# A change to a kernel

A Trainium2 kernel in raw Bass. Each change is traced through the code before it is run; then its result is given, and at the end why.

## The inputs

From the reference program:

~~~python
D_MODEL = 1024
BATCH = 1
SEQ = 512
DEPTH = 2
N_MIXERS = 2
MIX_WIDTH = D_MODEL
X_WIDTH = D_MODEL // 4
N_X_HEADS = 4
X_HEAD_DIM = X_WIDTH // N_X_HEADS
SEQ_MIX_WIDTH = MIX_WIDTH - X_WIDTH
LIN_HEAD_DIM = 128
N_LIN_HEADS = SEQ_MIX_WIDTH // LIN_HEAD_DIM
CONV_WIDTH = 4
CHUNK = 64
SB_HEAD_DIM = 64
N_SB_HEADS = SEQ_MIX_WIDTH // SB_HEAD_DIM
SB_BLOCK = 128
N_MEM = 256
D_FF = 4 * D_MODEL
EPS = 1e-6
N_A_LAYERS = (DEPTH + 1) // 2
N_B_LAYERS = DEPTH // 2
IN_A = 4 * SEQ_MIX_WIDTH + 2 * N_LIN_HEADS + X_WIDTH
IN_B = 3 * SEQ_MIX_WIDTH + X_WIDTH
DEPTH_2 = 1
MEM_LEN = 256
POOL_WIDTH = D_MODEL // 2
POOL_WINDOWS = (2, 4, 8, 16)
POOL_GROUPS = len(POOL_WINDOWS)
POOL_GROUP_WIDTH = POOL_WIDTH // POOL_GROUPS
DIFF_HEADS = 4
DIFF_HEAD_DIM = 64
DIFF_V_DIM = 2 * DIFF_HEAD_DIM
Q_WIDTH = DIFF_HEADS * 2 * DIFF_HEAD_DIM
ATTN_WIDTH = DIFF_HEADS * DIFF_V_DIM
MIX_WIDTH_2 = POOL_WIDTH + ATTN_WIDTH
Q_BLOCK = 128
ROPE_THETA = 10000.0
CROSS_HEADS = 4
NORM_EPS = 1e-6
def setup_inputs(seed=0):
    out = dict(first_inputs(seed))
    for name, value in second_inputs(seed + 1).items():
        if name != "x":
            out[name + "_2"] = value
    return out
def setup_inputs(seed=0):
    import zlib
    import numpy as np
    out = dict(_drawn_inputs(seed))
    spreads = {}
    factors = {'mem_norm': 3.485,
     'dt_bias_a': 8.0,
     'g_mix_2': 8.0,
     'pool_scale_2': 8.0,
     'lambda_q1_2': 8.0,
     'lambda_k1_2': 8.0,
     'lambda_q2_2': 4.113,
     'lambda_k2_2': 8.0,
     'g_subln_2': 34.511,
     'g_cross_2': 8.0,
     'g_mem_2': 8.0,
     'g_mlp_2': 16.411,
     'g_final_2': 8.03}
    for name, (base, spread) in spreads.items():
        noise = np.random.default_rng([zlib.crc32(name.encode()), seed]).standard_normal(out[name].shape)
        drawn = base * np.exp(spread * noise) if base else spread * noise
        out[name] = jnp.asarray(drawn.astype(out[name].dtype))
    for name, factor in factors.items():
        out[name] = (out[name] * factor).astype(out[name].dtype)
    return out
~~~

## The kernel

This version passes the check below. Parts that the changes do not touch are left out, as marked.

~~~python
import numpy as np
import concourse.bass as bass
from concourse import mybir
from contextlib import ExitStack
F32 = mybir.dt.float32
F32R = mybir.dt.float32r
ALU = mybir.AluOpType
ACT = mybir.ActivationFunctionType
AX = mybir.AxisListType
P = 128
S = 512
D = 1024
KD = D // P
# ... lines 14 to 19 left out
UC = 256
# ... lines 21 to 31 left out
U0, NU, KIND = {}, {}, []
for _name, _n, _kind in PHASES:
    U0[_name], NU[_name] = len(KIND), _n
# ... lines 35 to 37 left out
R0 = {name: u - KEY_UNITS * (u > KEYS) for name, u in U0.items()}
del KIND[KEYS:KEYS + KEY_UNITS]
RING = len(KIND)
EMPTIED = {k: [2 * KIND[:u].count(k) for u in range(RING + 1)] for k in ("act", "dve")}
SPLITS = ["mem", "A.in", "A.mix", "A.mlp", "B.in", "B.mix", "B.mlp", "C.in", "mem2", "C.mix", "C.cross", "C.att", "C.mlp"]
# ... lines 43 to 63 left out
SB_ALL = 1280
# ... lines 65 to 70 left out
emptied_act emptied_dve eps first0 first1 first2 first3 gate_silu gated gc_mm hh hi hi0 hl kb kq_mm kr_mm kv_t kv_tr l2sq
l2ss lam lam_act lo load0 load1 lo0 lt lv_p lv_x lv_y lv_yc ma_exp ma_max ma_nm ma_o ma_out ma_p
ma_pt ma_ri ma_s ma_tr mem2_in mem_in0 mem_in1 mem_in2 mem_in3 mixed o_mm ob_mm late_in ors ort osq oss out_dma
out_ready ow par_in gains_in pool_mm pool_s pool_z qd rcnt_in rk rope_cos rope_done rope_in
df_b rows_in rows_tr rq rs rsc rv sb_z sb_half sb_keep sb_beta sb_first sb_scan sb_w sb_t sb_at sb_o
# ... lines 76 to 80 left out
def program(nc, ws, xt_in, memt_in, memt2_in, par_in, con_in, rope_in, rcnt_in, out):
    ctx = ExitStack()
    with ctx:
        def sb(name, shape, dt=F32, scope=ctx, align=32):
            return scope.enter_context(nc.sbuf_tensor(name, shape, dt, align_bytes=align))
        sems = {}
        for name in SEMAPHORES.split():
# ... lines 88 to 113 left out
        HL = sb("HL", [P, KD, S], F32R, align=2048)
        HH = sb("HH", [P, KD, S], F32R)
        XT = sb("XT", [P, KD, S])
        STG = [sb(f"STG{i}", [P, KD, UC]) for i in range(2)]
        WH = [sb(f"WH{i}", [P, KD, UC], F32R) for i in range(2)]
        WL = [sb(f"WL{i}", [P, KD, UC], F32R) for i in range(2)]
# ... lines 120 to 133 left out
        PS = ctx.enter_context(nc.psum_tensor("PS", [P, 8, 512], F32))
# ... lines 135 to 148 left out
        with ExitStack() as sc:
# ... lines 150 to 162 left out
            TMP = [[sb(f"TMP{i}_{j}", [P, S], scope=sc) for j in range(3)] for i in range(2)]
# ... lines 164 to 177 left out
        with ExitStack() as sc:
# ... lines 179 to 183 left out
            KEEP0 = sb("KEEP0", [P, SB_ALL + 4], scope=sc)
            ABUF = sb("ABUF", [P, SB_ALL], scope=sc)
# ... lines 186 to 201 left out
        YF = Y[:, :, :].rearrange("p k n -> p (k n)")
# ... lines 203 to 209 left out
        KEEP = [KEEP0[:, 0:SB_ALL + 1], YF[:, SB_ALL:2 * SB_ALL + 1]]
        BETA = [YF[:, 0:SB_ALL], YF[:, 2 * SB_ALL + 4:3 * SB_ALL + 4]]
        AWT = ABUF
        FIRST = SQ[:, :, :].rearrange("p k n -> p (k n)")[:, 0:513]
        DP0 = [YF[:, 0:SB_ALL], HIGH_END[:, 0:SB_ALL]]
        DP1 = LOW_END[:, 0:SB_ALL]
        HEAD_SQ = [t[:, SB_ALL:SB_ALL + S] for t in (YF, HIGH_END, LOW_END)] + [SQ[:, 3, :]]
# ... lines 217 to 222 left out
        KEY_WL = [KEY_WL0, HL[:, 4:8, :].rearrange("p a (c n) -> p (a c) n", c=2)]
# ... lines 224 to 242 left out
        ROWS_HI = YF[0:64, 0:384]
# ... lines 244 to 263 left out
        def segments(name):
            u, n = R0[name], NU[name]
# ... lines 266 to 287 left out
            return DF_OFF[b] + (0 if c == 0 else 256 if b == 1 else 1536)
        def sums_done(n):
            return SUMS.index(n) + 1
        def bcast_done(n):
            return NORMS.index(n) + 1
        def copies_done(n):
            return sum(1 for x in NORMS[:bcast_done(n)] if x not in POSTS)
        def split_done(q, k):
            return 8 * SPLITS.index(q) + k + 1
        def added(m):
# ... lines 298 to 303 stand in the diff
        KEY_FIRST, KEY_EARLY = 2, 3
        PAIRED = ("A.mlp", "B.qk", "B.mlp", "C.u")
        VIDX = {"C.v": 0}
# ... lines 307 to 313 stand in the diff
        SB_SCORES, SB_TURNED = 2048, 0
        SB_PARTS = ((0, 512), (512, SB_ALL))
        SB_OUT = (7, 3)
        SB_ROWS = (((3, 512), (0, 128)), ((2, 384), (1, 256)))
        def row_at(c, h, x):
            wide, narrow = SB_ROWS[c][0][1], SB_ROWS[c][1][1]
            return (0, wide)[x] if h == 0 else (wide + 2 * narrow, wide + narrow)[x]
        def sb_at(c, h, t, j):
            return row_at(c, h, 0 if t == SB_ROWS[c][0][0] else 1) + j * P
        block = ctx.enter_context(nc.Block())
        @block.sync
        def _(sp):
# ... lines 326 to 330 left out
            sp.wait_ge(sems["lo"], 1)
            sp.dma_start(STG[0][:, :, :].rearrange("p k n -> p (k n)"), ws[2]).then_inc(sems["load0"], 16)
            sp.dma_start(CON[:, :], con_in).then_inc(sems["const_in"], 16)
            sp.wait_ge(sems["lo"], 2)
# ... lines 335 to 337 left out
            for first, end, skip in ((2, KEYS // 2, 0), (KEYS // 2, RING // 2, KEY_UNITS)):
                with sp.Fori(first, end) as i:
                    for j in range(2):
                        sp.wait_ge(sems["lo"], lin(j - 1, 2, i))
# ... lines 342 to 349 left out
        def _(pool):
# ... lines 351 to 368 left out
            def split_lo(u):
                place = PAIRED.index([name for name in PAIRED if R0[name] + 1 == u][0])
                pool.wait_ge(sems["hi0"], KD // 2 + 1 + place)
                pool.wait_ge(sems["lo"], u)
                pool.tensor_tensor(WL[u % 2][:, 0:4, :], STG[u % 2][:, 0:4, :], WH[u % 2][:, 0:4, :].bitcast(F32), ALU.subtract)
                pool.wait_ge(sems["hi"], u + 1)
                pool.tensor_tensor(WL[u % 2][:, 4:8, :], STG[u % 2][:, 4:8, :], WH[u % 2][:, 4:8, :].bitcast(F32), ALU.subtract)\
                    .then_inc(sems["lo"], 1)
# ... lines 377 to 379 left out
            def load_keys(r):
# ... lines 381 to 383 left out
                if r % 2 == 0:
                    mix = "AB"[r // 2] + ".mix"
                    pool.wait_ge(sems["hh"], split_done(mix, KD - 1))
                    pool.wait_ge(sems["hl"], split_done(mix, KD - 1))
# ... lines 388 to 400 left out
            def level_masks(g):
                for lv in range(6):
                    for e in range(3):
                        if lv == 0:
                            pool.wait_ge(sems["lt"], 3 * g + e + 1)
                        elif lv == 2:
                            pool.wait_ge(sems["lv_x"], 18 * g + e + 1)
                        elif lv > 2:
# ... lines 409 to 467 left out
        def _(pe):
            I_ = con("ident")
            def mm(o, l, r, start, stop, **kw):
                return pe.matmul(o, l, r, start=start, stop=stop, **kw)
            def sum_tokens(name, nt=NB, between=None):
# ... lines 473 to 484 left out
                if between:
                    between()
# ... lines 487 to 501 left out
            def product(u, i, step, xh, xl, split=None, between=None, tiles=2, ready="hl", halfway=None, beside=None,
                        order=range(KD), behind=None):
                s = u % 2
                pe.wait_ge(sems["lo"], lin(u + 1, step, i))
                def step_k(j, k, n):
                    bank = PS[:, 2 * s + j, :]
                    wh, wl = WH[s][:, k, j * P:(j + 1) * P], WL[s][:, k, j * P:(j + 1) * P]
                    mm(bank, wh, xh[:, k, :], n == 0, False)
                    mm(bank, wh, xl[:, k, :], False, False)
                    return mm(bank, wl, xh[:, k, :], False, n == KD - 1)
                if split is not None:
                    wait_bank(u, 0, i, step)
                    wait_bank(u, 1, i, step)
                    for n, k in enumerate(order):
                        if halfway and n == KD // 2:
                            halfway()
                        pe.wait_ge(sems[ready], split(n))
                        for j in range(2):
                            last = step_k(j, k, n)
                            if n == KD - 1:
                                last.then_inc(sems["tile"], 1)
                        if behind:
                            behind(n)
                    return
                for j in range(tiles):
                    wait_bank(u, j, i, step)
                    for k in range(KD):
                        last = step_k(j, k, k)
                        if beside and k < KD - 1:
                            beside(8 * j + k)
                    last.then_inc(sems["tile"], 3 - tiles)
                    if between and j == 0:
                        between()
                    if beside:
                        beside(8 * j + KD - 1)
            def projection(name, split=None, norm=None, after=None, halfway=None, order=range(KD), behind=None, x=(HH, HL)):
                def fn(u, i, step):
                    r = u - R0[name]
                    first = r == 0 and i is None
                    if first and name in PAIRED:
                        return product_pair(u, split)
                    if first and name == "C.out":
                        return out_between_heads(u, last_apply)
                    if r == 1 and name in PAIRED:
                        return
                    product(u, i, step, x[0], x[1],
                            split=(lambda k: split_done(split, k)) if first and split else None,
                            between=(lambda: spread_tokens(norm)) if norm and r == 1 and i is None else None,
                            tiles=1 if name == "A.bg" else 2, halfway=halfway if first else None, order=order,
                            behind=behind if first else None)
                    if norm and first:
                        sum_tokens(norm)
                    if after and r:
                        after(r - 1)
                run_phase(pe, name, fn)
                if after:
                    after(NU[name] - 1)
            def product_pair(u, q):
                pe.wait_ge(sems["lo"], u + 1)
# ... lines 561 to 563 left out
                def of_hi(v, j, k):
                    bank = PS[:, 2 * (v % 2) + j, :]
                    wh, wl = WH[v % 2][:, k, j * P:(j + 1) * P], WL[v % 2][:, k, j * P:(j + 1) * P]
                    mm(bank, wh, HH[:, k, :], k == 0, False)
                    mm(bank, wl, HH[:, k, :], False, False)
                def of_lo(v, j, k):
                    bank = PS[:, 2 * (v % 2) + j, :]
                    last = mm(bank, WH[v % 2][:, k, j * P:(j + 1) * P], HL[:, k, :], False, k == KD - 1)
                    if k == KD - 1:
                        last.then_inc(sems["tile"], 1)
                for k in range(KD):
                    pe.wait_ge(sems["hh"], split_done(q, k))
                    of_hi(u, 0, k)
                    of_hi(u, 1, k)
                    if k == 0:
                        pe.wait_ge(sems["lo"], u + 2)
                    of_hi(u + 1, k % 2, k // 2)
                    pe.wait_ge(sems["hl"], split_done(q, k))
# ... lines 582 to 591 left out
            def memory_rows(u, xh, xl, split=None):
                s = u % 2
                if u == 0:
                    for k in range(KD):
                        if k < KD - 2:
                            pe.wait_ge(sems["lo0"], k // 2 + 1)
                        else:
                            pe.wait_ge(sems["lo"], 1)
                        pe.wait_ge(sems["hl"], split_done(split, k))
                        for t in range(MB):
                            bank = early_bank(0, t)
                            xs = slice(t * P, (t + 1) * P)
                            mm(bank, xh[:, k, xs], WH[0][:, k, :], k == 0, False)
                            mm(bank, xl[:, k, xs], WH[0][:, k, :], False, False)
                            last = mm(bank, xh[:, k, xs], WL[0][:, k, :], False, k == KD - 1)
# ... lines 607 to 612 left out
                else:
                    pe.wait_ge(sems["lo"], u + 1)
                for t in range(MB):
# ... lines 616 to 619 left out
                    for k in range(KD):
                        if split is not None and t == 0:
                            pe.wait_ge(sems["hl"], split_done(split, k))
                        if u == 1 and (t, k) == (0, 4):
                            pe.wait_ge(sems["lo"], 2)
                        mm(bank, xh[:, k, xs], WH[s][:, k, :], k == 0, False)
                        mm(bank, xl[:, k, xs], WH[s][:, k, :], False, False)
                        last = mm(bank, xh[:, k, xs], WL[s][:, k, :], False, k == KD - 1)
                    last.then_inc(sems["tile"], 1)
            def value_rows(u, beside):
                s, r = u % 2, u - R0["B.v"]
                pe.wait_ge(sems["lo"], u + 1)
                for t in range(NB):
# ... lines 633 to 635 left out
                    elif t % 2 == 0 and p < 3:
                        pe.wait_ge(sems["emptied_dve"], emptied("dve", R0["B.memq"], p - 1))
                    elif t % 2 == 0 and p < 5:
                        pe.wait_ge(sems["emptied_act"], emptied("act", R0["B.v"] + (p - 3) // 2, (p - 3) % 2))
                    elif t % 2 == 0:
# ... lines 641 to 643 left out
                    for k in range(KD):
                        mm(bank, HH[:, k, xs], WH[s][:, k, :], k == 0, False)
                        mm(bank, HL[:, k, xs], WH[s][:, k, :], False, False)
                        last = mm(bank, HH[:, k, xs], WL[s][:, k, :], False, k == KD - 1)
# ... lines 648 to 650 left out
            def memory_beside(a, q, k, v, places, ready):
# ... lines 652 to 661 left out
                def turn(i):
                    pe.wait_ge(sems["ma_p"], 8 * a + i + 1)
                    if i % 2:
                        pe.wait_ge(sems["ma_pt"], 8 * a + i)
                    elif i:
                        pe.wait_ge(sems["ma_out"], 4 * a + i // 2)
                    for b in range(2):
                        for m in range(MB):
                            last = pe.transpose(PS[:, tbank, m * MEM + b * P:m * MEM + (b + 1) * P],
                                                HALF[i % 2][:, b * MEM + m * P:b * MEM + (m + 1) * P], I_)
                    last.then_inc(sems["ma_tr"], 1)
# ... lines 673 to 681 left out
                def step(n):
                    for i in range(8):
                        if n == places["every"] * i + places["scores"]:
                            scores(i)
                        if n == places["every"] * i + places["turn"]:
                            turn(i)
# ... lines 688 to 690 left out
            def cross_attention(q, k, v):
# ... lines 692 to 703 left out
                def turn(h):
                    e = h % 2
                    pe.wait_ge(sems["ma_p"], 16 + h + 1)
                    for b in range(NB):
                        for m in range(MB):
                            last = pe.transpose(PS[:, head_bank(h) + m, b * P:(b + 1) * P],
                                                PROB[e][:, b * MEM + m * P:b * MEM + (m + 1) * P], I_)
                    last.then_inc(sems["ma_tr"], 1)
# ... lines 712 to 720 left out
                for h in range(4):
                    if h + 2 < 4:
                        scores(h + 2)
                    turn(h)
# ... lines 725 to 739 left out
            def mlp(L):
# ... lines 741 to 746 left out
                for r in range(2 if name in PAIRED else 0, n4):
                    product(ub + r, None, 0, xh, xl, split=(lambda k: split_done(name, k)) if r == 0 else None,
                            between=(lambda: spread_tokens(name)) if r == 1 else None)
                    if r == 0:
                        sum_tokens(name)
                with pe.Fori(0, QUARTERS - 1) as q:
                    for r in range(n4):
                        product(ub + 4 + r, q, 8, uh, ul, ready="ul",
                                split=(lambda k: lin(32 * L + k + 1, 8, q)) if r == 0 else None)
                    for r in range(n4):
                        product(ub + 8 + r, q, 8, xh, xl)
                for r in range(n4):
                    product(ub + 28 + r, None, 0, uh, ul, ready="ul",
                            split=(lambda k: 32 * L + 24 + k + 1) if r == 0 else None)
            def memory_keys(r, n0, n1):
                wl, last = KEY_WL[r % 2], None
                for n in range(n0, n1):
# ... lines 764 to 767 left out
                    last = mm(out, wl[:, k, c], KXH[:, k, :], False, k == KD - 1)
                return last
            def finish_post(name):
# ... lines 771 to 777 left out
                sum_tokens(name, between=first_keys)
# ... lines 779 to 787 left out
            def delta_net():
# ... lines 789 to 838 left out
                def invert(g, between, behind):
                    for lv in range(1, 6):
# ... lines 841 to 844 left out
                        between(lv)
# ... lines 846 to 983 left out
                    last = pe.transpose(PS[:, bank, b * P:(b + 1) * P], NRM[:, 1, c:c + 1].to_broadcast([P, P]), I_)
                last.then_inc(sems["ob_mm"], 1)
            def norms_beside(n):
                if n == 0:
                    pe.wait_ge(sems["t1"], 3)
                    norm_sums(1, 4)
                if n == 1:
                    norm_rows(3, 3)
                    norm_rows(4, 4)
# ... lines 993 to 998 stand in the diff
                    wh, wl = WH[v % 2][:, k, j * P:(j + 1) * P], WL[v % 2][:, k, j * P:(j + 1) * P]
                    mm(bank, wh, HH[:, k, :], n == 0, False)
                    mm(bank, wh, HL[:, k, :], False, False)
                    last = mm(bank, wl, HH[:, k, :], False, n == KD - 1)
                    if n == KD - 1:
                        last.then_inc(sems["tile"], 1)
                pe.wait_ge(sems["lo"], u + 2)
                for n in range(KD):
                    pe.wait_ge(sems["hl"], split_done("A.mix", n))
# ... lines 1008 to 1013 left out
                for v in range(u + 2, u + NU["A.out"]):
                    product(v, None, 0, HH, HL)
            def stick_scores(n):
                g, c = n // 2, n % 2
                if n:
                    pe.wait_ge(sems["sb_beta"], n)
                for h, bank in ((0, 1), (1, 2), (0, 0), (1, 1)):
                    if (h, bank) == (1, 1):
                        pe.wait_ge(sems["sb_half"], n + 1)
                    hs = slice(64 * h, 64 * h + 64)
                    for x, (t, w) in enumerate(SB_ROWS[c]):
                        o = row_at(c, h, x)
                        a, b = max(o, 512 * bank), min(o + w, 512 * bank + 512)
                        if a < b:
                            last = mm(PSF[:, SB_SCORES + a:SB_SCORES + b], QB[hs, g, t * P:(t + 1) * P], KB[hs, g, a - o:b - o],
                                      True, True, skip_group_check=True)
# ... lines 1030 to 1038 stand in the diff
                        else:
                            pe.wait_ge(sems["emptied_act"], emptied("act", R0["B.v"] + 2, 0))
                        for o in range(*SB_PARTS[h], P):
                            last = pe.transpose(PSF[:, SB_TURNED + o:SB_TURNED + o + P], BETA[n % 2][:, o:o + P], I_)
                        last.then_inc(sems["sb_t"], 1)
                def apply(n):
                    g, c = n // 2, n % 2
                    pe.wait_ge(sems["sb_at"], 2 * n + 2)
                    if n == 2:
                        pe.wait_ge(sems["emptied_act"], emptied("act", R0["B.v"] + 2, 1))
                    if c == 0 and g >= 2:
                        pe.wait_ge(sems["hl"], split_done("B.mix", g))
                    for i, (t, j) in enumerate(SB_BLOCKS[c]):
                        for h in range(2):
                            o = sb_at(c, h, t, j)
                            last = mm(PS[64 * h:64 * h + 64, SB_OUT[g % 2], t * P:(t + 1) * P], VB[:, g, j, 64 * h:64 * h + 64],
# ... lines 1055 to 1066 stand in the diff
                        pe.wait_ge(sems["df_exp"], 8 * h)
                    for c, b in ((0, 1), (1, 3), (0, 3), (1, 2), (0, 2), (1, 0), (0, 0), (1, 1)):
                        if b == 1 and c:
                            pe.wait_ge(sems["df_b"], h + 1)
                        last = mm(PSF[:, score_at(c, b):score_at(c, b) + DF_WID[b]], QC[64 * c:64 * c + 64, h, b * P:(b + 1) * P],
                                  KC[64 * c:64 * c + 64, h, 0:DF_WID[b]], True, True)
                        if b == 1:
                            last.then_inc(sems["df_s" if c else "df_b"], 1)
                def pooled(g):
                    pe.wait_ge(sems["pool_z"], g + 1)
# ... lines 1077 to 1079 left out
                def memory_part(r, t):
# ... lines 1081 to 1083 left out
                    if t == 0:
                        pe.wait_ge(sems["lo"], u + 1)
                        if r:
                            pe.wait_ge(sems["emptied_act"], emptied("act", u - 1, 1))
                    for k in range(KD):
                        if r == t == 0:
                            pe.wait_ge(sems["hl"], split_done("mem2", k))
                        mm(out, MH2[:, k, c], WH[s][:, k, :], k == 0, False)
                        mm(out, ML2[:, k, c], WH[s][:, k, :], False, False)
                        last = mm(out, MH2[:, k, c], WL[s][:, k, :], False, k == KD - 1)
                    last.then_inc(sems["tile"], 1)
                def turn(h, r):
                    n = 3 * h + r
                    if n:
                        pe.wait_ge(sems["df_at"], n)
                    for j in ((0,), (1, 3), (2,))[r]:
                        for b in range(j, NB):
                            o = SB_OFF[j] + (b - j) * P - 512 * r
                            last = pe.transpose(PS[:, 7, o:o + P], DP0[h % 2][:, DF_OFF[b] + j * P:DF_OFF[b] + (j + 1) * P], I_)
                    last.then_inc(sems["df_tr"], 1)
# ... lines 1104 to 1112 left out
                def last_gates(u):
                    pe.wait_ge(sems["lo"], u + 1)
                    for j in range(2):
                        pe.wait_ge(sems["mixed"], 3 + j)
                        for k in range(KD):
                            wh, wl = WH[u % 2][:, k, j * P:(j + 1) * P], WL[u % 2][:, k, j * P:(j + 1) * P]
                            mm(PS[:, 6 + j, :], wh, HH[:, k, :], k == 0, False)
                            mm(PS[:, 6 + j, :], wh, HL[:, k, :], False, False)
                            last = mm(PS[:, 6 + j, :], wl, HH[:, k, :], False, k == KD - 1)
# ... lines 1122 to 1132 left out
                product(ug, None, 0, HH, HL)
                product(ug + 1, None, 0, HH, HL, between=lambda: pooled_pair(0))
                sum_tokens("mem2", MB)
                product(ug + 2, None, 0, HH, HL, between=lambda: pooled_pair(2))
# ... lines 1137 to 1141 left out
                for h in range(3):
# ... lines 1143 to 1145 left out
                    turn(h, 0)
                    memory_part(h + 1, 0)
                    turn(h, 1)
                    apply(h, 0)
                    memory_part(h + 1, 1)
                    turn(h, 2)
# ... lines 1152 to 1156 left out
            def out_between_heads(u, apply):
# ... lines 1158 to 1164 left out
                def tile_k(k):
                    pe.wait_ge(sems["hl"], split_done("C.mix", k))
                    for j in range(2):
                        bank = PS[:, 2 * (u % 2) + j, :]
                        wh, wl = WH[u % 2][:, k, j * P:(j + 1) * P], WL[u % 2][:, k, j * P:(j + 1) * P]
                        mm(bank, wh, HH[:, k, :], k == 0, False)
                        mm(bank, wh, HL[:, k, :], False, False)
                        last = mm(bank, wl, HH[:, k, :], False, k == KD - 1)
# ... lines 1173 to 1187 left out
                pe.wait_ge(sems["lo"], u + 1)
# ... lines 1189 to 1227 left out
            projection("A.qkv", split="A.in", norm="A.in", halfway=lambda: turn_keys(1))
            projection("A.memq")
            projection("A.bg")
# ... lines 1231 to 1259 left out
            for r in range(NU["A.gate"]):
                product(R0["A.gate"] + r, None, 0, HH, HL, between=lambda: beside_gate(2 * r),
# ... lines 1262 to 1268 left out
            projection("B.qk", split="B.in", norm="B.in")
            projection("B.memq")
            memory_b = memory_beside(1, lambda h: MQB[(h % 2) * 64:(h % 2) * 64 + 64, h // 2, :],
                                     lambda h: KT_MEM[1][(h % 2) * 64:(h % 2) * 64 + 64, h // 2, :],
                                     lambda h, m: V_MEM[1][:, m, h * 64:h * 64 + 64], VALUE_PLACES,
                                     lambda: pe.wait_ge(sems["emptied_dve"], emptied("dve", R0["B.memq"], 1)))
            def beside_values(n):
                memory_b(n)
                if n in STICK_PLACES:
# ... lines 1278 to 1285 stand in the diff
            projection("C.u", split="C.in", norm="C.in")
            projection("C.qk")
            projection("C.v", after=turn_values("C.v"))
            last_apply = layer_c_mixer()
            projection("C.out")
            projection("C.cq", split="C.cross", norm="C.cross", x=(UPH, UPL))
            pe.wait_ge(sems["ck"], 2 * KEY_UNITS)
            cross_attention(lambda h, c: CQ[:, 2 * h + c, :], lambda h, c: CK[:, KEY_AT[h] + c, :],
                            lambda h, c, m: CV[:, m, h * 256 + c * P:h * 256 + (c + 1) * P])
            pe.wait_ge(sems["hl"], split_done("C.att", 5))
            projection("C.co", split="C.att")
# ... lines 1297 to 1300 left out
        def _(act):
            def A(o, i, f, **kw):
                return act.activation(o, i, f, **kw)
            def split_hi(u, i=None, step=0):
# ... lines 1305 to 1308 left out
                A(WH[s][:, :, :], STG[s][:, :, :], ACT.Copy).then_inc(sems["hi"], 1)
            def split_hi_half(u, half):
# ... lines 1311 to 1316 left out
                A(WH[s][:, ks, :], STG[s][:, ks, :], ACT.Copy).then_inc(sems["hi" if half else "hi0"], 1)
            def square(name, k, src, n=S):
# ... lines 1319 to 1321 left out
                elif m >= 4:
                    act.wait_ge(sems["sqa"], added(m - 4))
                A(SQ[:, m % 4, 0:n], src, ACT.Square).then_inc(sems["sq"], 1)
            def operand(q, sums, src, gain, ready, used=None, hh=HH, n=S, k0=0, k1=KD):
# ... lines 1326 to 1329 left out
                    A(hh[:, k, 0:n], src[:, k, 0:n], ACT.Copy, scale=par(gain, k)).then_inc(sems["hh"], 1)
# ... lines 1331 to 1337 left out
            def units(name, norm=None, evac=None, behind=None, post=None):
                def fn(u, i, step):
                    first = u == R0[name] and i is None
                    if post and u == R0[name] + NU[name] - 1:
# ... lines 1342 to 1424 left out
                        act.wait_ge(sems["keys_x"], 16 * (L + 1))
                        for k in range(KD):
                            A(KXH[:, k, :], KEY_X[:, k, :], ACT.Copy, scale=par("g_mem", k)).then_inc(sems["key_hi"], 1)
                        key_weights(2 * L)
                return fn
            def key_tiles(r):
                act.wait_ge(sems["key_mm"], r + 1)
                A(CK[:, KEY_AT[r]:KEY_AT[r] + 2, :].rearrange("p f n -> p (f n)"), PS[:, 7, :], ACT.Copy).then_inc(sems["ck"], 1)
            def out_tile(name, sums):
# ... lines 1434 to 1440 stand in the diff
            def x_new(name, k):
                act.wait_ge(sems["x_new"], 8 * POSTS.index(name) + k + 1)
            def half_soft(a, i):
                sbank, e = MEM_BANKS[a][0], i % 2
                act.wait_ge(sems["ma_nm"], 8 * a + i + 1)
                if i >= 2:
                    act.wait_ge(sems["ma_tr"], 8 * a + i - 1)
                for b in range(2):
                    A(HALF[e][:, b * MEM:(b + 1) * MEM], PS[:, sbank, b * MEM:(b + 1) * MEM], ACT.Exp, scale=64 ** -0.5,
                      bias=MST[:, e, 1, b:b + 1], accum_out=MST[:, e, 2, b:b + 1]).then_inc(sems["ma_exp"], 1)
            def half_turned(a, i):
                act.wait_ge(sems["ma_tr"], 8 * a + i + 1)
# ... lines 1453 to 1468 left out
            def cross_attention(scale):
                def soft(h):
                    e = h % 2
                    act.wait_ge(sems["ma_nm"], 16 + h + 1)
                    if h >= 2:
                        act.wait_ge(sems["ma_tr"], 16 + h - 1)
# ... lines 1475 to 1477 left out
                def turned(h):
                    e = h % 2
                    act.wait_ge(sems["ma_tr"], 16 + h + 1)
# ... lines 1481 to 1499 left out
            def mix_hi(q, k, src):
                A(HH[:, k, :], src, ACT.Copy).then_inc(sems["hh"], 1)
            def delta_net():
# ... lines 1503 to 1580 left out
                for n, k in enumerate((6, 7, 0, 1, 2)):
                    if n >= 2:
                        act.wait_ge(sems["gated0"], n - 1)
                    mix_hi("A.mix", k, QKV[:, k, :] if k < NT else CX[:, k - NT, :])
                squares(1)
                roots(1)
                for k in (3, 4, 5):
                    act.wait_ge(sems["gated"], k - 2)
                    mix_hi("A.mix", k, QKV[:, k, :])
            def stick_parts(n):
                e = n % 2
                act.wait_ge(sems["sb_z"], n + 1)
                if n >= 2:
                    act.wait_ge(sems["sb_w"], 2 * n - 2)
                z = PSF[:, SB_SCORES:SB_SCORES + SB_ALL]
                A(KEEP[e][:, 0:SB_ALL], z, ACT.Sigmoid, scale=-1.0).then_inc(sems["sb_keep"], 1)
                if n >= 2:
                    act.wait_ge(sems["sb_t"], 2 * n - 2)
                A(BETA[e], z, ACT.Sigmoid).then_inc(sems["sb_beta"], 1)
# ... lines 1600 to 1604 left out
                        act.wait_ge(sems["sb_o"], n)
                    A(AWT[:, a:b], PSF[:, SB_TURNED + a:SB_TURNED + b], ACT.Copy).then_inc(sems["sb_at"], 1)
            def stick_breaking():
                for n in range(12):
                    if n + 1 < 12:
                        stick_parts(n + 1)
                    stick_turned(n)
                    if n == 2:
                        for k in (6, 7):
                            mix_hi("B.mix", k, MO[:, k - NT, :])
                    if n % 2 == 0 and n >= 2:
                        pair_out(n // 2 - 1)
                    if n == 10:
                        split_hi(R0["B.out"] + 1)
                pair_out(NT - 1)
            def pair_out(g):
                act.wait_ge(sems["sb_o"], 2 * g + 2)
                A(HH[:, g, :], PS[:, SB_OUT[g % 2], :], ACT.Copy).then_inc(sems["hh"], 1)
# ... lines 1623 to 1629 left out
            def value_units(name, dst):
                turned = values(name, dst)
                for r in range(NU[name]):
# ... lines 1633 to 1635 left out
                turned(NU[name] - 1)
# ... lines 1637 to 1642 left out
            for k in range(0, KD, 2):
                act.wait_ge(sems[f"first{k // 2}"], 16)
                A(WH[0][:, k:k + 2, :], STG[0][:, k:k + 2, :], ACT.Copy).then_inc(sems["hi"] if k == KD - 2 else sems["hi0"], 1)
# ... lines 1646 to 1653 left out
            def stream_hi(k0, k1):
                act.wait_ge(sems[f"x_in{k0 // 4}"], 16)
                for k in range(k0, k1):
                    A(HH[:, k, :], XT[:, k, :], ACT.Copy, scale=par("pre_mix0", k)).then_inc(sems["hh"], 1)
# ... lines 1658 to 1705 left out
            def square_qk(t):
                if t >= 4:
                    act.wait_ge(sems["l2ss"], t - 3)
                elif t == 0:
# ... lines 1710 to 1735 left out
            def beside_memory(i):
# ... lines 1737 to 1739 left out
                elif i == 1:
                    decays_1()
                elif i == 2:
                    split_hi(R0["A.gate"] + 2)
                elif i == 3:
                    square_qk(6)
                    square_qk(7)
                elif i == 4:
                    square_qk(8)
                    square_qk(9)
                elif i == 5:
                    decays_2()
                    split_hi(R0["A.out"])
                elif i == 6:
# ... lines 1754 to 1757 left out
                elif i == 7:
# ... lines 1759 to 1785 left out
            def beside_memory(i):
                if i == 1:
                    value_tiles(0, 0)
                elif i == 2:
                    value_tiles(0, 1)
                elif i == 3:
                    split_hi(R0["B.v"] + 2)
                elif i == 4:
                    value_tiles(1, 0)
                elif i == 5:
# ... lines 1796 to 1804 stand in the diff
            value_tiles(2, 1)
            stick_breaking()
            A(WARM[:, :], EPST[:, :], ACT.Sqrt)
            units("B.out", evac=out_tile("B.out", "B.post"), post="B.post", behind=key_operand(1))
            operand("B.mlp", "B.mlp", XT, "pre_mlp1", lambda k: x_new("B.post", k), used=R0["B.mlp"])
            key_tiles(2)
            mlp(1)
            operand("C.in", "C.in", XT, "g_mix", lambda k: x_new("B.post2", k), used=R0["C.u"])
            key_tiles(3)
            units("C.u", norm="C.in")
# ... lines 1815 to 1837 left out
            def exponentials(h, c):
# ... lines 1839 to 1842 left out
                elif h >= 2:
# ... lines 1844 to 1848 left out
            def turned_weights(h, r):
# ... lines 1850 to 1852 left out
                n = SB_ALL - 1024 if r == 2 else 512
# ... lines 1854 to 1868 left out
            def head_operand(h):
                act.wait_ge(sems["df_g"], 2 * h + 2)
                mix_hi("C.mix", 4 + h, GC_[:, 4 + h, :])
# ... lines 1872 to 1875 left out
            for g in range(4):
                act.wait_ge(sems["mixed"], g + 1)
                mix_hi("C.mix", g, GC_[:, g, :])
# ... lines 1879 to 1905 left out
            for r in range(NU["C.out"]):
# ... lines 1907 to 1922 left out
        def _(dve):
# ... lines 1924 to 1927 left out
            def split_lo(u, i=None, step=0):
                s = u % 2
                dve.wait_ge(sems["hi"], lin(u + 1, step, i))
                tt(WL[s][:, :, :], STG[s][:, :, :], WH[s][:, :, :].bitcast(F32), ALU.subtract).then_inc(sems["lo"], 1)
            def operand_lo(q, src, gain, hh=HH, hl=HL, n=S, k0=0, k1=KD):
                for k in range(k0, k1):
                    dve.wait_ge(sems["hh"], split_done(q, k))
                    stt(hl[:, k, 0:n], src[:, k, 0:n], par(gain, k), hh[:, k, 0:n].bitcast(F32), ALU.mult, ALU.subtract)\
                        .then_inc(sems["hl"], 1)
# ... lines 1937 to 1939 left out
            def units(name, norm=None, evac=None, behind=None, post=False):
                def fn(u, i, step):
                    first = u == R0[name] and i is None
                    if norm and first:
                        if name in PAIRED:
                            dve.wait_ge(sems["lo"], u + 2)
# ... lines 1946 to 1954 left out
                    if not (norm and first) and u + 2 < RING and not (post and u == R0[name] + NU[name] - 1):
# ... lines 1956 to 1970 left out
            def mlp(L):
# ... lines 1972 to 1988 left out
                for r in range(4):
                    if r == 0:
                        if name in PAIRED:
                            dve.wait_ge(sems["lo"], ub + 2)
# ... lines 1993 to 2094 left out
            def mix_lo(q, n, src, k=None):
                k = n if k is None else k
                dve.wait_ge(sems["hh"], split_done(q, n))
                tt(HL[:, k, :], src, HH[:, k, :].bitcast(F32), ALU.subtract).then_inc(sems["hl"], 1)
            def delta_net():
# ... lines 2100 to 2188 left out
                def recur(g):
                    for b in range(NB):
                        i = 9 * g + 3 * (b - 1)
                        if b:
# ... lines 2193 to 2195 left out
                            if g and b < 3:
                                mix_lo("A.mix", b - 1, CX[:, b + 5 - NT, :], b + 5)
# ... lines 2198 to 2242 left out
                for q, k in enumerate((0, 1, 2)):
                    mix_lo("A.mix", 2 + q, QKV[:, k, :], k)
# ... lines 2245 to 2248 left out
            def stick_first():
                dve.memset(FIRST, 0.0).then_inc(sems["sb_first"], 1)
                dve.memset(KEEP[0][:, SB_ALL:SB_ALL + 1], 0.0).then_inc(sems["sb_first"], 1)
                dve.wait_ge(sems["sb_first"], 1)
                dve.tensor_copy(FIRST[:, 384:512], con("ident")).then_inc(sems["sb_first"], 1)
            def stick_breaking():
                def scan(n):
                    e, c = n % 2, n % 2
                    dve.wait_ge(sems["sb_keep"], n + 1)
                    for h in range(2):
                        for x, (t, w) in sorted(enumerate(SB_ROWS[c]), reverse=h == 1):
                            o = row_at(c, h, x)
                            keep = KEEP[e][:, o + 1:o + w + 1][:, ::-1]
                            dve.tensor_tensor_scan(keep, keep, FIRST[:, 513 - w:513][:, ::-1], 0.0, ALU.mult, ALU.max)\
                                .then_inc(sems["sb_scan"], 1)
                def weights(n):
                    e = n % 2
                    dve.wait_ge(sems["sb_beta"], n + 1)
                    for h in range(2):
                        a, b = SB_PARTS[h]
                        dve.wait_ge(sems["sb_scan"], 4 * n + 2 * h + 2)
# ... lines 2270 to 2280 stand in the diff
                            mix_lo("B.mix", q, MO[:, k - NT, :], k)
                    if n % 2 == 1 and n >= 3:
                        mix_lo("B.mix", g + 1, PS[:, SB_OUT[(g - 1) % 2], :], g - 1)
                    weights(n)
                split_lo(R0["B.out"] + 1)
                mix_lo("B.mix", NT + 1, PS[:, SB_OUT[(NT - 1) % 2], :], NT - 1)
            def vstage(name):
                def evac(u, i, step, j):
                    t = 2 * (u - R0[name]) + j
# ... lines 2290 to 2294 left out
            for k in range(0, KD, 2):
# ... lines 2296 to 2300 left out
                tt(WL[0][:, ks, :], STG[0][:, ks, :], WH[0][:, ks, :].bitcast(F32), ALU.subtract)\
                    .then_inc(sems["lo"] if k == KD - 2 else sems["lo0"], 1)
                operand_lo("mem", MX, "mem_norm", MH, ML, MEM, k, k + 2)
            for half in range(2):
# ... lines 2305 to 2309 left out
                tt(WL[1][:, ks, :], STG[1][:, ks, :], WH[1][:, ks, :].bitcast(F32), ALU.subtract)\
                    .then_inc(sems["lo" if half else "lo0"], 1)
# ... lines 2312 to 2380 left out
            def rows():
                dve.wait_ge(sems["sc_act"], 8)
                lo = ROWS_HI[32:64]
                sc(tt(lo.bitcast(F32R), PS[32:64, 5, P:4 * P], lo, ALU.subtract))
# ... lines 2385 to 2396 left out
            for r in range(NU["A.gate"]):
                u = R0["A.gate"] + r
                for i in ((0, 1, 2, 3), (4, 5, 6), (7,))[r]:
# ... lines 2400 to 2403 left out
                    elif i == 1:
                        decays_1()
                    elif i == 3:
                        decays_2()
                    elif i == 5:
# ... lines 2409 to 2418 left out
            for q, k in enumerate((3, 4, 5)):
                mix_lo("A.mix", 5 + q, QKV[:, k, :], k)
# ... lines 2421 to 2440 left out
            stick_breaking()
# ... lines 2442 to 2493 left out
            def top(h, c):
# ... lines 2495 to 2501 left out
                some = 1 if c else 3
                tt(first, first, con("causal_add").unsqueeze(1).to_broadcast([P, some, P]), ALU.add).then_inc(sems["df_mask"], 1)
# ... lines 2504 to 2558 left out
            for h in range(3):
# ... lines 2560 to 2562 left out
                mix_lo("C.mix", h, GC_[:, h, :])
                difference(h + 1)
            mix_lo("C.mix", 3, GC_[:, 3, :])
# ... lines 2566 to 2592 left out
            mix_lo("C.mix", 4, GC_[:, 4, :])
# ... lines 2594 to 2596 left out
            mix_lo("C.mix", 5, GC_[:, 5, :])
            head_gated(3)
            mix_lo("C.mix", 6, GC_[:, 6, :])
            mix_lo("C.mix", 7, GC_[:, 7, :])
            split_lo(R0["C.mem"] + 5)
            for r in range(NU["C.out"]):
# ... lines 2603 to 2624 left out
def kernel(**inputs):
# ... lines 2626 to 2632 left out
    def place(name, w, c0=0, r0=0, at=0, n=None):
        for r in range(NU[name] if n is None else n):
# ... lines 2635 to 2715 left out
~~~

## The check

Each version is built for the chip and then run in the instruction-level simulator with its race detector on. The run must end, and the outputs must be finite and agree with the reference within bounds. A version can fail by a data race, a semaphore race, a deadlock, NaN or inf, wrong values, a read of memory that it has not written, or a refusal by the build. The simulator fills memory that was never written with NaN and refuses most reads of bytes that still belong to an earlier tile.

## Change 1, to the kernel above

~~~diff
--- before.py
+++ after.py
@@ -298,6 +298,9 @@
             return ADD_BASE[m // 8] + max(m % 8, 1)
         def mlp_tiles(L):
             return (UPH, UPL, HH, HL) if L == 2 else (HH, HL, UPH, UPL)
+        OUT_EARLY = 5
+        def out_bank(name, u, j):
+            return PS[:, OUT_EARLY + j if u == R0["B.out"] else 2 * (u % 2) + j, :]
         def head_bank(h):
             return 4 * (h % 2) + (2 if h < 2 else 0)
         POSTS = ["A.post", "A.post2", "B.post", "B.post2"]
@@ -307,7 +310,7 @@
         MEM_BANKS = ((4, 7), (3, 7))
         GATE_PLACES = {"scores": 0, "turn": 8, "weigh": 12, "every": 5}
         VALUE_PLACES = {"scores": 1, "turn": 16, "weigh": 24, "every": 10}
-        STICK_PLACES = (62,)
+        STICK_PLACES = (62, 90)
         def value_bank(p):
             return (2, 0, 1, 2, 0, 3)[p]
         SB_BLOCKS = (((3, 0), (3, 1), (3, 2), (3, 3), (0, 0)), ((2, 0), (2, 1), (1, 0), (2, 2), (1, 1)))
@@ -993,6 +996,23 @@
                 if n == 2:
                     pe.wait_ge(sems["gated"], 1)
                     norm_rows(5, 5)
+            def out_beside_stick(u, order):
+                steps = [(k, j) for k in range(KD) for j in range(2)]
+                def some(count):
+                    for _ in range(count):
+                        n, j = steps.pop(0)
+                        if n == j == 0:
+                            pe.wait_ge(sems["lo"], u + 1)
+                            pe.wait_ge(sems["sb_beta"], 12)
+                        k, bank = order[n], PS[:, OUT_EARLY + j, :]
+                        pe.wait_ge(sems["hl"], split_done("B.mix", n))
+                        wh, wl = WH[u % 2][:, k, j * P:(j + 1) * P], WL[u % 2][:, k, j * P:(j + 1) * P]
+                        mm(bank, wh, HH[:, k, :], n == 0, False)
+                        mm(bank, wh, HL[:, k, :], False, False)
+                        last = mm(bank, wl, HH[:, k, :], False, n == KD - 1)
+                        if n == KD - 1:
+                            last.then_inc(sems["tile"], 1)
+                return some
             def out_beside_norms(u, order):
                 def step_k(v, j, n):
                     k, bank = order[n], PS[:, 2 * (v % 2) + j, :]
@@ -1030,9 +1050,11 @@
                     if (h, bank) == (0, 1):
                         last.then_inc(sems["sb_half"], 1)
                 last.then_inc(sems["sb_z"], 1)
-            def stick_breaking():
-                def turn(n):
+            def stick_breaking(out):
+                def turn(n, between=None):
                     for h in range(2):
+                        if between:
+                            between[h]()
                         pe.wait_ge(sems["sb_w"], 2 * n + h + 1)
                         if n:
                             pe.wait_ge(sems["sb_at"], 2 * n - 1 + h)
@@ -1055,12 +1077,16 @@
                                       AWT[:, o:o + P], i == 0 and c == 0, j == t, skip_group_check=True)
                     last.then_inc(sems["sb_o"], 1)
                 for n in range(12):
-                    if n + 1 < 12:
+                    if 0 < n < 11:
                         stick_scores(n + 1)
+                    if n == 11:
+                        out(2)
                     if n:
                         apply(n - 1)
-                    turn(n)
+                    turn(n, (lambda: out(2), lambda: out(1)) if n == 11 else None)
+                out(2)
                 apply(11)
+                out(9)
             def layer_c_mixer():
                 def scores(h):
                     if h:
@@ -1278,8 +1304,9 @@
                     stick_scores(STICK_PLACES.index(n))
             for r in range(NU["B.v"]):
                 value_rows(R0["B.v"] + r, beside_values)
-            stick_breaking()
-            projection("B.out", split="B.mix", order=(6, 7, 0, 1, 2, 3, 4, 5))
+            stick_breaking(out_beside_stick(R0["B.out"], (6, 7, 0, 1, 2, 3, 4, 5)))
+            for r in range(1, NU["B.out"]):
+                product(R0["B.out"] + r, None, 0, HH, HL)
             finish_post("B.post")
             mlp(1)
             finish_post("B.post2")
@@ -1434,7 +1461,7 @@
                 def evac(u, i, step, j):
                     k = 2 * (u - R0[name]) + j
                     act.wait_ge(sems["tile"], 2 * u + j + 1)
-                    bank = PS[:, 2 * (u % 2) + j, :]
+                    bank = out_bank(name, u, j)
                     square(sums, k, bank)
                     A(Y[:, k, :], bank, ACT.Copy).then_inc(sems["emptied_act"], 1)
                 return evac
@@ -1796,9 +1823,8 @@
                     value_tiles(1, 1)
                     split_hi(R0["B.out"])
                 elif i == 6:
+                    stick_parts(0)
                     value_tiles(2, 0)
-                elif i == 7:
-                    stick_parts(0)
             act.preload_act_table_set("natural_log_exp_and_others")
             act.wait_ge(sems["rsc"], sums_done("B.in"))
             memory_halves(1, MO, beside_memory)
@@ -2270,11 +2296,13 @@
                         tt(BETA[e][:, a:b], BETA[e][:, a:b], KEEP[e][:, a + 1:b + 1], ALU.mult)\
                             .then_inc(sems["sb_w"], 1)
                 split_lo(R0["B.out"])
-                dve.wait_ge(sems["ma_tr"], 16)
-                dve.memset(KEEP[1][:, SB_ALL:SB_ALL + 1], 0.0).then_inc(sems["sb_first"], 1)
-                dve.wait_ge(sems["sb_first"], 4)
+                dve.wait_ge(sems["sb_first"], 3)
                 for n in range(12):
                     g = n // 2
+                    if n == 1:
+                        dve.wait_ge(sems["ma_tr"], 16)
+                        dve.memset(KEEP[1][:, SB_ALL:SB_ALL + 1], 0.0).then_inc(sems["sb_first"], 1)
+                        dve.wait_ge(sems["sb_first"], 4)
                     scan(n)
                     if n == 3:
                         for q, k in enumerate((6, 7)):
~~~

### Trace

1. The hunks, in order.
   - `OUT_EARLY = 5` and `out_bank`: B.out's first unit moves to PSUM banks 5 and 6. The others keep `2 * (u % 2) + j`.
   - `STICK_PLACES = (62, 90)`: `stick_scores(1)` moves into the value phase.
   - `out_beside_stick`: 16 steps (8 k, 2 j), with waits on `lo`, `sb_beta` and `hl`, and an increment of `tile`.
   - PE `stick_breaking(out)`: scores are issued for 0 < n < 11 only, and `out(...)` calls are added.
   - `projection("B.out")` becomes `product` for units 1 and up.
   - ACT `out_tile` reads `out_bank`, and `stick_parts(0)` moves from place 7 to place 6.
   - DVE: the memset of `KEEP[1]`'s last column and its waits move to n == 1.

2. Step count. The calls are `out(2)` at n = 11, `out(2)` and `out(1)` in `turn(11)`, `out(2)`, then `out(9)`. That is 2+2+1+2+9 = 16, equal to `len(steps)`. Scores: n = 0 and 1 come from the places, and the loop n = 1..10 gives 2..11. All 12 are issued once and in order, so `sb_z` counts are unchanged.

3. Are banks 5 and 6 free? `SB_SCORES = 2048` and `SB_ALL = 1280` cover floats 2048..3327: banks 4, 5 and half of 6. Their last contents are scores(11), read by ACT in two Sigmoids, KEEP first and then BETA. PE waits `sb_beta` >= 12, which fires on the second. ScalarE is strict FIFO, so both reads are over. The turned weights use banks 0..2 and `SB_OUT` is (7, 3), so nothing else lands in 5 or 6 while this group is open. The start flag at n == 0 clears bits only in its own bank, and bank 5 and bank 6 each hold one group. The Trainium skill, page PSUM, makes the zero region one bank by the written quadrants, so apply's open group in bank 3 keeps its bits.

4. Could PE block at n = 11? `out(2)` needs `lo` >= u+1. DVE issues `split_lo(R0["B.out"])` before its loop, after ACT's `split_hi` at place 5. It also needs `sb_beta` 12. ACT runs `stick_parts(11)` first in its n = 10 trip, waiting for `sb_z` 12 (PE n = 10), `sb_w` 20 (weights(9)) and `sb_t` 20 (turn(9)). All precede PE's n = 11, so this does not hang.

5. `hl` indices. The order (6,7,0,...,5) must match DVE's. DVE does indices 0 and 1 (k 6, 7) at n = 3, then index g+1 with k = g-1 at odd n: n = 3 gives index 2, k 0; n = 5 gives index 3, k 1; n = 11 gives index 6, k 4. After the loop comes index 7, k 5. `order[n]` agrees at each.
   - Before `apply(11)` the calls consume indices up to (3, j=0), needing DVE n = 5 at most.
   - `out(9)` needs index 6, done in DVE n = 11 before weights(11), from pair_out(4), which needs `sb_o` 10.
   - It also needs index 7, from pair_out(5), which waits `sb_o` 12. `apply(11)` is issued ahead of it, so no cycle arises. `mix_lo` waits for `hh` first, so HH is covered too.

6. `tile`. The new code increments once per j at n == 7, two in all, as the old split path did. Unit 0's completion still follows `hl` index 7. ACT's evac then writes Y (over BETA and KEEP) and SQ (over FIRST). scan(11) and weights(11) precede index 7 on DVE, and `turn(11)` precedes it on PE, so those overwrites stay ordered.

7. Units 1 onward. `product(R0+1)` writes two of banks 0..3, just used by the turned weights and bank 3. `apply(11)` waited `sb_at` 24, so ACT's reads of 0..2 are done. `hl` index 7 covers both readers of bank 3 (`pair_out` before `hh`, `mix_lo` itself), and `out(9)` has waited on it. Its `lo` u+2 comes from the split_hi at n == 10 and the later split_lo.

8. Reuse of banks 5 and 6 afterwards; the lines of `finish_post` are partly left out. `product(R0+2)` calls `wait_bank`, whose body is left out. If it follows the two-slot ring, it waits for unit R0's `emptied_act`, after ACT has read bank 5+j. The sums for B.post also need the last tile's squares, later in ACT's FIFO than `Copy` of unit 0. A key product goes to bank 7 by `key_tiles`. No conflicting access is visible.

9. Does place 90 deadlock? Value steps run 0..95, and place 90 is r = 2, t = 3, k = 2. `stick_scores(1)` waits `sb_beta` 1 from `stick_parts(0)`, now first at ACT's place 6. That needs `sb_z` 1 from place 62. Memory places: scores(7) 71, turn(6) 76, weigh(6) 84, turn(7) 86, weigh(7) 94. Only weigh(7) and the end of value tile (2,1) lie beyond 90, and neither is needed by ACT at place 6; value_tiles(1,1) before it ends at step 63.

10. Does scores(1) overwrite scores(0) too early? The same wait on `sb_beta` 1 follows both Sigmoids. The memory phase uses banks 3 and 7 and values use 0..3. scores(0) already held 4..6 from place 62.

11. A quieter edge: `stick_parts(1)` writes YF 1280..2559 and 2564..3843, and used to be behind `sb_z` 2, issued after weigh(7). Now `sb_z` 2 can fire before weigh(7) at 94. Could weigh(7)'s operand be in that space? ACT runs `value_tiles(2, 1)` before `stick_breaking()`. That waits for the last value tile, ending at step 95, after weigh(7); matmuls complete in program order. The edge is replaced.

12. `stick_parts(0)` earlier: it writes KEEP0 and YF 0..1279 while halves 6 and 7 may be live. HALF's location is left out. The `ma_tr` 16 guard on column YF 2560 suggests an overlap around there, not in BETA[0], but the printed lines do not prove it. Sigmoid after Exps costs a table load; the skill's ScalarE page says a back-end pass places it.

13. DVE `sb_first`. `stick_first` gives three increments; wait 3 covers FIRST and `KEEP[0]`'s end before scan(0). At n == 1 the memset follows `ma_tr` 16, gives 4, and the wait on 4 precedes scan(1), the first reader of that column. ACT's write of `KEEP[1][:, 0:SB_ALL]` is disjoint. scan(0) and weights(0) touch only KEEP0 and BETA[0], gated by `sb_keep` and `sb_beta`.

14. Legality: the new matmuls are copies of `step_k` with the same dtypes, N = 512 in one bank. `between[h]()` indexes a two-tuple for h 0 and 1.

15. Weighing. No fault was found. The riskiest access is the early B.out accumulation over the score banks, closed by `pe.wait_ge(sems["sb_beta"], 12)`. The residual doubt is the hidden placement of HALF against BETA[0] and the hidden bank choices in `finish_post`. The forecast is that the version passes.

Verdict before the run: it passes the check (chance of passing: 82 in 100).

### Result

The version passed the check.

## Why change 1 passed

A near version failed with a data race:

~~~text
RaceCondition: Single-core race (core 0)
READ(HH) without proper synchronization with prior op WRITE(HH) which is Activation instruction #538, but this READ is only synchronized with Activation instructions through #537.
Prior Instruction I-10309 : ACT Activation wait:S[sb_o]>=12 out=[dt.float32r@HH_set+2560:[[4096, 128], [1, 512]]] in=[dt.float32@PS_set+1536:[[4096, 128], [1, 512]], 0, 1, 0] func=ActivationFunctionType.Copy  update:S[hh]++1
[cut]
~~~

From that version to this one:

~~~diff
--- before.py
+++ after.py
@@ -1087,5 +1087,5 @@
                 out(2)
                 apply(11)
-                out(7)
+                out(9)
             def layer_c_mixer():
                 def scores(h):
~~~

The early B.out accumulation is split into counted pieces, and the B.out units after it call `product` without `split`, so they wait for no operand column. The rule comes from the code. The 16 entries of `steps` must all be popped, because only the entries with n = 7 wait for `split_done("B.mix", 7)` and increment `tile`. The calls give 2+2+1+2+9 = 16. At n = 7, `order[7]` is 5. DVE's last `mix_lo` raises `hl` after waiting for the `hh` of `pair_out(NT - 1)`, so this wait orders both HH and HL column 5 before every later read.

With `out(7)` only 14 entries run and both n = 7 entries vanish. The message names the unordered write: `HH_set+2560`, which is 5 × 512 or column 5, copied from `PS_set+1536`, bank 3, after `S[sb_o]>=12`. PE was ordered only through #537, one Activation instruction short. The reader is likely the first `product` after `stick_breaking`. The two missing `tile` increments would likely also stall ACT's `out_tile`; that is not run.

Scores are kept from being overwritten in banks 5 and 6 by `pe.wait_ge(sems["sb_beta"], 12)`, which follows both Sigmoid reads of the last scores on ACT.

The trace in hindsight. Steps 2 and 5 decide it: the count of 16, and index 7 ordering HH as well. Step 7 adds that `out(9)` carries that wait into the later units. One slip, in step 13: "scan(0) and weights(0) touch only KEEP0 and BETA[0]". `scan(0)` also reads `FIRST[:, 513 - w:513]`, which the wait for `sb_first` 3 covers, so nothing changes. Steps 8 and 12 rested on left-out lines: `wait_bank`, `finish_post` and the place of HALF. The pass settles both doubts for the simulator, not for the chip. The other counts hold when redone: place 90 is r = 2, t = 3, k = 2, and seven entries precede `apply(11)`.

To carry over. When an accumulation is split into counted pieces among other work, add up the pieces and check that the last one, carrying the final operand wait and the completion increments, is issued before later products that read those operands without waits.
